# A change to a kernel

A Trainium2 kernel in raw Bass. Each change is traced through the code before it is run; then its result is given, and at the end why.

## The inputs

From the reference program:

~~~python
D_MODEL = 1024
BATCH = 1
SEQ = 512
DEPTH = 1
MIX_WIDTH = D_MODEL
MOBA_WIDTH = MIX_WIDTH // 2
MOBA_HEAD_DIM = 64
MOBA_HEADS = MOBA_WIDTH // MOBA_HEAD_DIM
MOBA_BLOCK = 256
MOBA_TOPK = 3
QUERY_CHUNK = 128
GDN_WIDTH = MIX_WIDTH - MOBA_WIDTH
GDN_HEAD_DIM = 128
GDN_HEADS = GDN_WIDTH // GDN_HEAD_DIM
GDN_CONV = 4
GDN_CHUNK = 64
IN_SPLITS = (MOBA_WIDTH,) * 4 + (GDN_WIDTH,) * 4 + (GDN_HEADS, GDN_HEADS)
IN_WIDTH = sum(IN_SPLITS)
RMS_EPS = 1e-6
NEG_INF = -1e30
CHUNK = 64
EPS = 1e-6
LRU_WIDTH = D_MODEL
LRU_HEADS = 8
LRU_HEAD_DIM = LRU_WIDTH // LRU_HEADS
LRU_CONV = 4
LRU_C = 8.0
CONV_WIDTH = D_MODEL
CONV_GROUPS = 8
CONV_K = 3
N_BRANCHES = 2
IN_COLS = 2 * LRU_WIDTH + 3 * CONV_WIDTH + N_BRANCHES * D_MODEL
PEER_HEADS = 8
PEER_NKEYS = 128
PEER_N = PEER_NKEYS * PEER_NKEYS
PEER_DKEY = 256
PEER_HALF = PEER_DKEY // 2
PEER_TOPK = 16
PEER_BLOCK = 128
_drawn_inputs = setup_inputs
def setup_inputs(seed=0):
    out = dict(first_inputs(seed))
    for name, value in second_inputs(seed + 1).items():
        if name != "x":
            out[name + "_2"] = value
    return out
def setup_inputs(seed=0):
    import zlib
    import numpy as np
    out = dict(_drawn_inputs(seed))
    spreads = {}
    factors = {'norm1_g_2': 2.831,
     'conv_a_b_2': 15.427,
     'b_a_2': 64.0,
     'b_x_2': 64.0,
     'norm2_g_2': 26.392,
     'final_g_2': 8.077}
    for name, (base, spread) in spreads.items():
        noise = np.random.default_rng([zlib.crc32(name.encode()), seed]).standard_normal(out[name].shape)
        drawn = base * np.exp(spread * noise) if base else spread * noise
        out[name] = __import__('jax').numpy.asarray(drawn.astype(out[name].dtype))
    for name, factor in factors.items():
        out[name] = (out[name] * factor).astype(out[name].dtype)
    return out
~~~

## The kernel

This version passes the check below. Parts that the changes do not touch are left out, as marked.

~~~python
from contextlib import ExitStack
from itertools import groupby
import concourse.bass as bass
from concourse import mybir
F32 = mybir.dt.float32
F32R = mybir.dt.float32r
BF16 = mybir.dt.bfloat16
U32 = mybir.dt.uint32
ALU = mybir.AluOpType
ACT = mybir.ActivationFunctionType
AX_X = mybir.AxisListType.X
P = 128
T = 512
TT = T // P
D = 1024
DC = D // P
# ... lines 17 to 28 left out
L_HEADS = 8
# ... lines 30 to 46 left out
    def value(self):
        return self.done + self.n if self.i is None else self.i * self.per + (self.done + self.n)
    def add(self, ins):
        self.n += 1
        ins.then_inc(self.sem, 1)
    def wait(self):
        self.eng.wait_ge(self.sem, self.value())
    def __call__(self, ins):
        self.add(ins)
        self.wait()
    def end(self):
        assert self.i is None or self.n == self.per, (self.n, self.per)
def after(count):
    return count + 1
class Kit:
    def __init__(self, nc, ctx):
        self.nc, self.ctx, self.used, self.over = nc, ctx, [], []
    def sb(self, name, shape, dt=F32, ctx=None, side=None):
        return (ctx or self.ctx).enter_context(self.nc.sbuf_tensor(name, shape, dt, side=side))
    def sem(self, name):
        self.used.append(self.nc.alloc_semaphore(name=name))
        return self.used[-1]
    def credit(self):
        engines = (self.nc.sync, self.nc.scalar, self.nc.vector, self.nc.tensor)
        for n, sem in enumerate(self.used):
            engines[n % len(engines)].sem_inc(sem, 1)
        self.begin()
    def begin(self):
        self.nc.all_engine_barrier()
        for _, group in groupby(enumerate(self.over), lambda at: at[1].num - at[0]):
            nums = [sem.num for _, sem in group]
            self.nc.gpsimd.sem_clear(range(nums[0], nums[-1] + 1))
# ... lines 79 to 84 stand in the diff
        return [self.sem(f"{name}{i}") for i in range(n)]
def refined_rsqrt(chain, dve, out, root, square_sum, tmp, scale):
    chain(dve.tensor_scalar(square_sum, square_sum, scale, EPS, ALU.mult, ALU.add))
    chain(dve.reciprocal(out, root))
    chain(dve.tensor_tensor(tmp, out, out, ALU.mult))
    chain(dve.tensor_tensor(tmp, tmp, square_sum, ALU.mult))
    chain(dve.tensor_scalar(tmp, tmp, -0.5, 1.5, ALU.mult, ALU.add))
    chain(dve.tensor_tensor(out, out, tmp, ALU.mult))
class NormAndTurn:
    def __init__(self, nc, k, tag, out, weight, xs, stat, rooted=False):
        self.k, self.out, self.w0, self.xs, self.stat, self.rooted = k, out, COLS[weight][0], xs, stat, rooted
        self.vec, self.sq, self.root, self.scaled, self.turned, self.his, self.los = (
            k.sem(f"{tag}_{n}") for n in ("vec", "sq", "root", "scaled", "turned", "hi", "lo"))
    def squares(self, act, x_in=None):
        k, stat = self.k, self.stat
        for t in range(TT):
            if x_in is not None:
                act.wait_ge(x_in[t], 16)
            act.activation(self.xs[t], k.xh[:, t, :], ACT.Square, accum_out=stat[:, t:t + 1]).then_inc(self.sq, 1)
        act.wait_ge(self.sq, TT)
        act.activation(stat[:, TT:2 * TT], stat[:, 0:TT], ACT.Sqrt, scale=1.0 / D, bias=k.eps[:, 0:1]).then_inc(self.root, 1)
    def highs(self, act):
        k = self.k
        for c in range(DC):
            act.wait_ge(self.turned, c + 1)
            act.activation(self.out[0][:, c, :], k.ps[c][:, :], ACT.Copy, scale=k.cols[:, self.w0 + c:self.w0 + c + 1]
                           ).then_inc(self.his, 1)
    def scale(self, dve):
        k, stat = self.k, self.stat
        if not self.rooted:
            dve.wait_ge(self.root, 1)
        refined_rsqrt(Chain(dve, self.vec), dve, stat[:, 2 * TT:3 * TT], stat[:, TT:2 * TT], stat[:, 0:TT],
# ... lines 117 to 127 left out
    def tensor(self, pe):
        k = self.k
        for t in range(TT):
            pe.wait_ge(self.scaled, t + 1)
            for c in range(DC):
                mm = pe.transpose(k.ps[c][:, t * P:(t + 1) * P], self.xs[t][:, c * P:(c + 1) * P], k.ident[:, :])
# ... lines 134 to 137 left out
def project_first(nc, k, io, src, w8, proj, gates, z_raw):
# ... lines 139 to 146 left out
    with ExitStack() as st:
# ... lines 148 to 158 left out
        acc_done, silu_done, squared, summed, rooted, unit = (
            k.sems(f"p_{n}", 2) for n in ("acc_done", "silu_done", "squared", "summed", "rooted", "unit"))
# ... lines 161 to 192 left out
        with nc.Block() as block:
# ... lines 194 to 212 left out
            def _(pool):
                pool.memset(k.ident[:, :], 0.0).then_inc(ident_zero, 1)
                pool.wait_ge(ident_zero, 1)
                pool.affine_select(out=k.ident[:, :], in_=k.ident[:, :], compare_op=ALU.not_equal, fill=1.0,
# ... lines 217 to 235 left out
            def _(pe):
# ... lines 237 to 239 left out
                pe.transpose(k.ps[6][:, 0:n_first], rows[0][0:n_first, :], k.ident[0:n_first, 0:n_first]).then_inc(rows_turned, 1)
                pe.transpose(k.ps[7][:, 0:n_rest], rows[1][0:n_rest, :], k.ident[0:n_rest, 0:n_rest]).then_inc(rows_turned, 1)
# ... lines 242 to 261 left out
                def turn_gates():
                    pe.wait_ge(ba_kept, after(1))
                    for t in range(TT):
                        mm = pe.transpose(k.ps[5][:, t * BA:(t + 1) * BA], ba_t[:, t * P:(t + 1) * P], k.ident[0:BA, 0:BA])
                    mm.then_inc(w8_product, 1)
                def body(i, convolved, square, scaled):
                    for n in range(step):
# ... lines 269 to 284 left out
                        if n == 0 and scaled:
                            for h in range(2):
                                pe.wait_ge(ba_kept, after(2))
                                pe.wait_ge(squared[h], after(i - 1))
                                pe.wait_ge(rooted[h], after(i - 2))
# ... lines 290 to 292 left out
            def _(act):
# ... lines 294 to 324 left out
                def body(i, convolved, square, scaled):
                    for n in range(step):
# ... lines 327 to 342 left out
                        if n == 1 and scaled:
                            for h in range(2):
                                act.wait_ge(summed[h], after(i - 1))
                                act.wait_ge(unit[h], after(i * 2 - 4))
                                act.activation(root[h][:, :], k.ps[4 + h][:, :], ACT.Sqrt, bias=k.eps[:, 0:1]).then_inc(rooted[h], 1)
# ... lines 348 to 356 left out
            def _(dve):
# ... lines 358 to 385 left out
                def body(i, convolved, square, scaled):
# ... lines 387 to 396 left out
                    if scaled:
                        for h in range(2):
                            dve.wait_ge(rooted[h], after(i - 1))
# ... lines 400 to 435 left out
def attention(nc, k, io, xt, raw, proj, mixed):
# ... lines 437 to 441 left out
    with ExitStack() as st:
# ... lines 443 to 464 left out
        with nc.Block() as block:
# ... lines 466 to 480 left out
            def _(pe):
                for t in range(TT):
                    for j in range(4):
                        mm = pe.transpose(k.ps[t][:, j * P:(j + 1) * P], proj[:, V0 + j, t * P:(t + 1) * P], k.ident[:, :])
# ... lines 485 to 494 left out
                def turn(i, n):
# ... lines 496 to 498 left out
                    for kt in range(qt + 1):
                        mm = pe.transpose(k.ps[2 + n % 2][:, kt * P:(kt + 1) * P], probs[:, n % 3, kt * P:(kt + 1) * P], k.ident[:, :])
                    mm.then_inc(turned, 1)
                def weigh(i, n):
                    p, b, qt = steps[n]
                    pe.wait_ge(kept_t, after(i * n_steps + n + 1))
                    pe.wait_ge(normed, before(i, n, 2))
                    for kt in range(qt + 1):
                        mm = pe.matmul(k.ps[4 + n % 2][:, 0:A_DH], probs_t[:, n % 2, kt * P:(kt + 1) * P],
                                       vtok[:, kt, bass.ds(i * (2 * P) + p * P + b * A_DH, A_DH)], start=(kt == 0), stop=(kt == qt))
                    mm.then_inc(weighted, 1)
                def project(i, n, part):
                    q, r = n // quarters, n % quarters
                    if r == 0:
                        return
                    j, b = z_of(i, q), z_of(i, q) % 2
                    if r == 1 and part == 0:
                        pe.wait_ge(w_lo[b], after(j // 2 + 1))
                        pe.wait_ge(z_kept, after(j))
                    at = (r - 1) * 8 + part * 4
                    for m in range(at, at + 4):
                        c, (w, x) = m // 3, ((whi, hi), (whi, lo), (wlo, hi))[m % 3]
                        mm = pe.matmul(k.ps[7][:, :], w[b][:, c, :], x[:, c, :], start=(m == 0), stop=(m == 3 * DC - 1))
                    if r == quarters - 1 and part == 1:
                        mm.then_inc(z_product, 1)
                for i in range(halves):
                    score(i, 0)
                    score(i, 1)
                    turn(i, 0)
                    for n in range(n_steps):
                        if n % 2 == 0 and n + 2 < n_steps:
                            score(i, n + 2)
                            score(i, n + 3)
                        project(i, n, 0)
                        if n + 1 < n_steps:
# ... lines 534 to 539 stand in the diff
                    ins = dve.memset(slopes[:, h:h + 1], 2.0 ** -(h + 1))
                ins.then_inc(slopes_made, 1)
                dve.wait_ge(slopes_made, after(1))
                dve.wait_ge(dist_made, after(2))
                for t in range(TT):
                    dve.wait_ge(v_turned, after(t + 1))
                    dve.tensor_copy(vtok[:, t, :], k.ps[t][:, :]).then_inc(v_kept, 1)
                def normalise(i, n):
                    p, b, qt = steps[n]
                    dve.wait_ge(exped, after(i * n_steps + n + 1))
                    dve.wait_ge(weighted, after(i * n_steps + n + 1))
                    chain(dve.reciprocal(stat[:, 3, n:n + 1], stat[:, 2, n:n + 1]))
                    dve.tensor_scalar(mixed[:, qt, bass.ds(i * (2 * P) + p * P + b * A_DH, A_DH)], k.ps[4 + n % 2][:, 0:A_DH],
                                      stat[:, 3, n:n + 1], None, ALU.mult).then_inc(normed, 1)
                def low(j):
                    dve.wait_ge(w_hi[j % 2], after(j // 2 + 1))
                    dve.tensor_tensor(wlo[j % 2][:, :, :], raw[j % 2][:, :, :], whi[j % 2][:, :, :].bitcast(F32), ALU.subtract
                                      ).then_inc(w_lo[j % 2], 1)
                low(0)
                for i in range(halves):
                    chain = Chain(dve, vec, i, 2 * n_steps, done=1)
                    dve.wait_ge(scored, after(i * n_steps))
                    for p in range(2):
                        dve.tensor_scalar(qs[p][:, :], proj[:, i * 2 + (Q0 + p), :], A_DH ** -0.5, None, ALU.mult
                                          ).then_inc(pair_ready, 1)
                        dve.tensor_copy(ks[p][:, :], proj[:, i * 2 + (K0 + p), :]).then_inc(pair_ready, 1)
                    for n, (p, b, qt) in enumerate(steps):
                        w = (qt + 1) * P
                        dve.wait_ge(scored, after(i * n_steps + n + 1))
                        dve.wait_ge(exped, before(i, n, 3))
                        dve.scalar_tensor_tensor(out=logits[:, n % 3, 0:w], in0=dist[:, T - w:T],
                                                 scalar=slopes[:, bass.ds(i * 4 + (2 * p + b), 1)], in1=score_bank[n % 3][:, 0:w],
                                                 op0=ALU.mult, op1=ALU.add).then_inc(logits_made, 1)
# ... lines 573 to 614 left out
def delta_prepare(nc, k, qkv, gates, kept):
# ... lines 616 to 618 left out
    with ExitStack() as st:
# ... lines 620 to 630 left out
        with nc.Block() as block:
            @block.vector
            def _(dve):
                with dve.Fori(0, TT // 2) as i:
# ... lines 635 to 667 left out
                    for a in range(2):
                        dve.wait_ge(s["ot_done"][a], after(i * LEVELS + 1))
                        dve.wait_ge(s["dm_ready"][a], after(i * last))
                        for h in range(H):
                            dve.tensor_tensor(mt[a][:, h, :], k.ident[:, :], ot[a][:, 0, h, :], ALU.subtract
# ... lines 673 to 726 left out
            def _(pe):
                with pe.Fori(0, TT // 2) as i:
# ... lines 729 to 738 left out
                    for a in range(2):
# ... lines 740 to 746 left out
                        mm.then_inc(s["qk_ready"][a], 1)
                        pe.wait_ge(s["gc_kept"][a], after(i * 2 + 2))
                        for h in range(H):
                            mm = pe.transpose(b3[:, h, :], kst[a][:, h, :], k.ident[:, :])
                        mm.then_inc(s["k_turned"][a], 1)
                        pe.wait_ge(s["k_kept"][a], after(i * H + H))
                        for h in range(H):
                            mm = pe.transpose(b3[:, h, :], vst[a][:, h, :], k.ident[:, :])
                        mm.then_inc(s["v_turned"][a], 1)
                    for a in range(2):
                        b0 = heads(k.ps[4 * a][:, :])
                        pe.wait_ge(s["mt_done"][a], after(i * MT + H))
                        pe.wait_ge(s["diff"][a], after(i * H + H))
                        for h in range(H):
                            mm = pe.transpose(b0[:, h, :], mt[a][:, h, :], k.ident[:, :])
                        mm.then_inc(s["m_turned"][a], 1)
                    for lv in range(1, LEVELS):
                        for a in range(2):
                            b0 = heads(k.ps[4 * a][:, :])
                            pe.wait_ge(s["m_done"][a], after(i * last + lv))
                            pe.wait_ge(s["ot_done"][a], after(i * LEVELS + lv + 1))
                            for h in range(H):
                                mm = pe.matmul(b0[:, h, :], ot[a][:, lv, h, :], m[a][:, h, :], start=True, stop=True)
                            mm.then_inc(s["x_ready"][a], 1)
                        for a in range(2):
                            b1, b2 = (heads(k.ps[4 * a + n][:, :]) for n in (1, 2))
                            pe.wait_ge(s["x_kept"][a], after(i * last + lv))
                            pe.wait_ge(s["mt_done"][a], after(i * MT + (H + lv - 1)))
                            if lv == 1:
                                pe.wait_ge(s["at_done"][a], after(i * H + H))
                                pe.wait_ge(s["intra_done"][a], after(i + 1))
                            for h in range(H):
                                if lv < last:
# ... lines 780 to 785 stand in the diff
    heads = lambda ap: ap.rearrange("p (h n) -> p h n", h=H)
    with ExitStack() as st:
        S = k.sb("s_S", [P, H, P], ctx=st)
        z, vn = (k.sb(f"s_{n}", [P, H, P], ctx=st) for n in ("z", "vn"))
        neg = k.sb("s_neg", [P, TT, H], ctx=st)
        ks, qs, tz, intra, upd, z_done, vn_done, o_kept, o_done, s_done, neg_done = (
            k.sem(f"s_{n}") for n in ("ks", "qs", "tz", "intra", "upd", "z_done", "vn_done", "o_kept", "o_done", "s_done", "neg_done"))
        b = [heads(k.ps[n][:, :]) for n in range(5)]
        k.begin()
        with nc.Block() as block:
            @block.tensor
            def _(pe):
                for c in range(TT):
                    tok = slice(c * P, (c + 1) * P)
                    if c:
                        pe.wait_ge(s_done, 1 + c * H)
                        for h in range(H):
                            mm = pe.matmul(b[0][:, h, :], qkv[:, H + h, tok], S[:, h, :], start=True, stop=True)
                        mm.then_inc(ks, 1)
                        pe.wait_ge(o_done, c * H - H)
                        for h in range(H):
                            mm = pe.matmul(b[1][:, h, :], qkv[:, h, tok], S[:, h, :], start=True, stop=True)
                        mm.then_inc(qs, 1)
                        pe.wait_ge(z_done, c * H)
                    for h in range(H):
                        src = z[:, h, :] if c else kept["v"][:, 0, h, :]
                        mm = pe.matmul(b[2][:, h, :], kept["inv"][:, c, h, :], src, start=True, stop=True)
                    mm.then_inc(tz, 1)
                    pe.wait_ge(vn_done, (c + 1) * H)
                    if c < TT - 1:
                        for h in range(H):
                            mm = pe.matmul(b[4][:, h, :], kept["kdec"][:, c, h, :], vn[:, h, :], start=True, stop=True)
                        mm.then_inc(upd, 1)
                    if c:
                        pe.wait_ge(o_kept, c)
# ... lines 821 to 826 stand in the diff
                dve.tensor_scalar(neg[:, :, :], kept["rates"][:, :, 0, :], -1.0, None, ALU.mult).then_inc(neg_done, 1)
                dve.wait_ge(neg_done, 1)
                dve.wait_ge(s_done, 1)
                for c in range(TT):
                    if c:
                        dve.wait_ge(ks, c)
                        dve.wait_ge(tz, c)
                        for h in range(H):
                            dve.scalar_tensor_tensor(out=z[:, h, :], in0=b[0][:, h, :], scalar=neg[:, c, h:h + 1],
                                                     in1=kept["v"][:, c, h, :], op0=ALU.mult, op1=ALU.add).then_inc(z_done, 1)
                    dve.wait_ge(tz, c + 1)
                    if c:
                        dve.wait_ge(intra, c)
                    for h in range(H):
                        dve.tensor_scalar(vn[:, h, :], b[2][:, h, :], beta[:, c, h:h + 1], None, ALU.mult).then_inc(vn_done, 1)
                    if c < TT - 1:
                        dve.wait_ge(upd, c + 1)
                        if c:
                            dve.wait_ge(qs, c)
                        for h in range(H):
                            dve.scalar_tensor_tensor(out=S[:, h, :], in0=S[:, h, :], scalar=kept["rates"][:, c, 1, h:h + 1],
                                                     in1=b[4][:, h, :], op0=ALU.mult, op1=ALU.add).then_inc(s_done, 1)
                    if c:
                        dve.wait_ge(o_kept, c + 1)
                        for h in range(H):
                            dve.scalar_tensor_tensor(out=o[:, c, h * P:(h + 1) * P], in0=b[1][:, h, :],
                                                     scalar=kept["rates"][:, c, 0, h:h + 1], in1=o[:, c, h * P:(h + 1) * P],
                                                     op0=ALU.mult, op1=ALU.add).then_inc(o_done, 1)
            @block.scalar
            def _(act):
                for c in range(TT):
                    act.wait_ge(intra, c + 1)
                    act.activation(o[:, c, :], k.ps[3][:, :], ACT.Copy).then_inc(o_kept, 1)
def gate_and_turn(nc, k, io, mixed, proj, out, raw):
    hi, lo = out
    H, half = G_HEADS, A_HEADS * A_DH
    with ExitStack() as st:
# ... lines 864 to 867 left out
        names = ("w_in", "raw_in", "sq_done", "summed", "rooted", "vec", "scaled", "gated", "turned", "m32_done", "hi_done", "lo_done")
        s = {n: k.sem(f"m_{n}") for n in names}
        k.begin()
        with nc.Block() as block:
# ... lines 872 to 878 left out
            def _(act):
# ... lines 880 to 883 left out
                act.activation(stat[:, 1, :], stat[:, 0, :], ACT.Sqrt, scale=1.0 / P, bias=k.eps[:, 0:1]).then_inc(s["rooted"], 1)
                for z in (Z0, DZ0):
                    for c in range(4):
                        act.activation(proj[:, z + c, :], proj[:, z + c, :], ACT.Silu).then_inc(s["gated"], 1)
                for c in range(DC):
                    act.wait_ge(s["m32_done"], c + 1)
                    act.activation(hi[:, c, :], m32[:, c % 2, :], ACT.Copy).then_inc(s["hi_done"], 1)
            @block.vector
            def _(dve):
                for t in range(TT):
                    dve.wait_ge(s["sq_done"], t + 1)
                    dve.tensor_reduce(stat[:, 0, t * H:(t + 1) * H], sq[:, t, :, :], AX_X, ALU.add).then_inc(s["summed"], 1)
                dve.wait_ge(s["rooted"], 1)
                refined_rsqrt(Chain(dve, s["vec"]), dve, stat[:, 2, :], stat[:, 1, :], stat[:, 0, :], stat[:, 3, :], 1.0 / P)
                for t in range(TT):
                    for h in range(H):
                        v = mixed[:, t, half + h * P:half + (h + 1) * P]
                        dve.tensor_scalar(v, v, stat[:, 2, t * H + h:t * H + h + 1], None, ALU.mult).then_inc(s["scaled"], 1)
                dve.wait_ge(s["w_in"], 16)
                def gate(c):
                    if c == DC:
                        return
                    z = Z0 + c if c < 4 else DZ0 + c - 4
                    dve.wait_ge(s["turned"], c + 1)
                    dve.wait_ge(s["gated"], c + 1)
                    if c >= 2:
                        dve.wait_ge(s["lo_done"], c - 1)
                    dve.scalar_tensor_tensor(out=m32[:, c % 2, :], in0=k.ps[c][:, :], scalar=1.0 if c < 4 else norm_w[:, 0:1],
                                             in1=proj[:, z, :], op0=ALU.mult, op1=ALU.mult).then_inc(s["m32_done"], 1)
                gate(0)
                for c in range(DC):
                    gate(c + 1)
                    dve.wait_ge(s["hi_done"], c + 1)
                    dve.tensor_tensor(lo[:, c, :], m32[:, c % 2, :], hi[:, c, :].bitcast(F32), ALU.subtract).then_inc(s["lo_done"], 1)
            @block.tensor
# ... lines 919 to 928 stand in the diff
        whi, wlo = ahead or ([k.sb(f"{tag}_{n}{b}", [P, D], F32R, ctx=st) for b in range(2)] for n in ("whi", "wlo"))
        split_from = 2 if ahead else 0
        warm = k.sb(f"{tag}_warm", [P, 1], ctx=st)
        raw_in, w_hi, w_lo = k.sems(f"{tag}_raw_in", 2), k.sems(f"{tag}_w_hi", 2), k.sems(f"{tag}_w_lo", 2)
        used, summed, next_in, total_squared, total = (
            k.sem(f"{tag}_{n}") for n in ("used", "summed", "next_in", "total_squared", "total"))
        squares = k.sb(f"{tag}_squares", [P, 2, D], ctx=st)
        if post is not None:
            stat = k.sb(f"{tag}_stat", [P, 5, TT], ctx=st)
            halves = k.sb(f"{tag}_halves", [P, TT, 2], ctx=st)
            post_w = k.sb(f"{tag}_post_w", [P, D], ctx=st)
            junk = k.sb(f"{tag}_junk", [P, 2, T], ctx=st)
            normed = k.sb(f"{tag}_normed", [P, 2, T], ctx=st)
            post_in, sq_done, sums_done, rooted, vec, normed_done = (
                k.sem(f"{tag}_{n}") for n in ("post_in", "sq_done", "sums_done", "rooted", "vec", "normed_done"))
        k.begin()
        with nc.Block() as block:
            @block.sync
            def _(sp):
                if post is not None:
                    sp.dma_start(post_w[:, :], post.partition_broadcast(P)).then_inc(post_in, 16)
                for c in range(2, DC):
                    if c - 2 >= split_from:
                        sp.wait_ge(w_lo[c % 2], (c - split_from) // 2)
                    sp.dma_start(raw[c % 2][:, :], weight[c * P:(c + 1) * P, :]).then_inc(raw_in[c % 2], 16)
                for to, part in next_loads:
                    sp.dma_start(to, part).then_inc(next_in, 16)
                if next_loads:
                    sp.wait_ge(next_in, 16 * len(next_loads))
            @block.vector
            def _(dve):
                for c in range(split_from, DC):
# ... lines 961 to 967 left out
                if post is None:
                    for n in range(2 * TT):
                        t, f = n // 2, slice(n % 2 * T, n % 2 * T + T)
                        dve.wait_ge(summed, n + 1)
                        dve.tensor_tensor(k.xh[:, t, f], k.xh[:, t, f], k.ps[n][:, :], ALU.add).then_inc(total, 1)
                    return
                chain = Chain(dve, vec)
                dve.wait_ge(sq_done, 2 * TT)
                dve.tensor_tensor(stat[:, 0, :], halves[:, :, 0], halves[:, :, 1], ALU.add).then_inc(sums_done, 1)
                dve.wait_ge(rooted, 1)
                refined_rsqrt(chain, dve, stat[:, 2, :], stat[:, 1, :], stat[:, 0, :], stat[:, 3, :], 1.0 / D)
                dve.wait_ge(post_in, 16)
                for n in range(2 * TT):
                    t, f = n // 2, slice(n % 2 * T, n % 2 * T + T)
                    if n >= 2:
                        dve.wait_ge(total, n - 1)
                    dve.scalar_tensor_tensor(out=normed[:, n % 2, :], in0=k.ps[n][:, :], scalar=stat[:, 2, t:t + 1],
                                             in1=post_w[:, f], op0=ALU.mult, op1=ALU.mult).then_inc(normed_done, 1)
                    dve.wait_ge(normed_done, n + 1)
                    dve.tensor_tensor(k.xh[:, t, f], k.xh[:, t, f], normed[:, n % 2, :], ALU.add).then_inc(total, 1)
            @block.tensor
            def _(pe):
                for c in range(DC):
                    b = c % 2
                    if c >= split_from:
                        pe.wait_ge(w_lo[b], (c - split_from) // 2 + 1)
                    for n in range(2 * TT):
                        t, f = n // 2, slice(n % 2 * T, n % 2 * T + T)
                        for x, w in ((hi, whi), (hi, wlo), (lo, whi)):
                            mm = pe.matmul(k.ps[n][:, :], x[:, c, t * P:(t + 1) * P], w[b][:, f],
                                           start=(c == 0 and x is hi and w is whi), stop=(c == DC - 1 and x is lo))
                        if c == DC - 1:
# ... lines 1000 to 1005 stand in the diff
                if post is not None:
                    for n in range(2 * TT):
                        act.wait_ge(summed, n + 1)
                        if n >= 2:
                            act.wait_ge(sq_done, n - 1)
                        act.activation(junk[:, n % 2, :], k.ps[n][:, :], ACT.Square,
                                       accum_out=halves[:, n // 2, n % 2:n % 2 + 1]).then_inc(sq_done, 1)
                    act.wait_ge(sums_done, 1)
                    act.activation(stat[:, 1, :], stat[:, 0, :], ACT.Sqrt, scale=1.0 / D, bias=k.eps[:, 0:1]).then_inc(rooted, 1)
                for t in range(TT):
                    act.wait_ge(total, 2 * t + 2)
                    if t >= 2:
                        act.wait_ge(total_squared, t - 1)
                    act.activation(squares[:, t % 2, :], k.xh[:, t, :], ACT.Square, accum_out=stat_next[:, t:t + 1]
                                   ).then_inc(total_squared, 1)
                act.wait_ge(total_squared, TT)
                act.activation(stat_next[:, TT:2 * TT], stat_next[:, 0:TT], ACT.Sqrt, scale=1.0 / D, bias=k.eps[:, 0:1])
XA, VB, CB, BB, GA, MA, MB = range(7)
W_COLUMNS = {XA: 0, GA: 1, VB: 2, BB: 3, CB: 4, MA: 5, MB: 6}
ATANH_TERMS = 9
def mixers(nc, k, io, src, out, raw, split_to, out_raw):
    hi, lo = src
    mhi, mlo = out
    w_dram = io["w_in_2"][0].rearrange("(c p) n -> p c n", p=P)
    last = L_HEADS - 1
    with ExitStack() as st:
        whi, wlo = split_to
        w_gate = k.sb("x_w_gate", [P, 2, P], ctx=st)
        work = k.sb("x_work", [P, 15, T], ctx=st)
        xc, r, ig, tau, den, e, a, mult, h, ge, vb, cv, yb, sa, sb_ = (work[:, n, :] for n in range(15))
        rate = k.sb("x_rate", [P, 4, L_HEADS], ctx=st)
        raw_in, w_hi, w_lo, product = (k.sems(f"x_{n}", 7) for n in ("raw_in", "w_hi", "w_lo", "product"))
        names = ("gate_in", "rate_act", "rate_done", "xc_done", "r_ready", "i_ready", "r_done", "i_done", "tau_done",
                 "sqrt_in", "mult_done", "vb_kept", "ge_done", "sa_done", "sb_done", "m_done", "hi_done", "lo_done", "vec", "cv_done", "bb_done", "out_hi")
        s = {n: k.sem(f"x_{n}") for n in names}
        lam0, nl = COLS["lam"]
        col = lambda name, i, j=0, per=L_HEADS: k.cols[:, bass.ds(i + (COLS[name][0] + j * per), 1)]
# ... lines 1043 to 1045 left out
        norm = NormAndTurn(nc, k, "x_norm", src, "norm1",
                           [work[:, 2 * t:2 * t + 2, :].rearrange("p a n -> p (a n)") for t in range(TT)], k.norm_stat, rooted=True)
        with nc.Block() as block:
            @block.sync
            def _(sp):
# ... lines 1051 to 1062 left out
                with sp.Fori(1, L_HEADS) as i:
# ... lines 1064 to 1068 left out
            def _(dve):
# ... lines 1070 to 1097 left out
                def split_out(c, n):
                    flat = lambda ap: ap[:, :, :].rearrange("p c n -> p (c n)")
                    dve.wait_ge(w_out_in, after(32))
                    dve.wait_ge(product[n], after(L_HEADS))
# ... lines 1102 to 1104 left out
                def head(i, more):
# ... lines 1106 to 1122 left out
                    dve.tensor_tensor(cv[:, :], vb[:, :], k.ps[2][:, :], ALU.mult).then_inc(s["cv_done"], 1)
                    dve.wait_ge(s["cv_done"], after(i + 1))
# ... lines 1125 to 1163 left out
                    assert chain.n == VEC, chain.n
                with dve.Fori(0, last) as i:
                    head(i, True)
                head(last, False)
            @block.tensor
            def _(pe):
                def section(i, n, first=False):
                    pe.wait_ge(w_lo[n], after(i + 1))
                    for c in range(DC):
                        if first:
                            norm.low_ready(pe, c)
                        for w, x in ((whi, hi), (whi, lo), (wlo, hi)):
                            mm = pe.matmul(k.ps[n][:, :], w[n][:, c, :], x[:, c, :], start=(c == 0 and w is whi and x is hi),
                                           stop=(c == DC - 1 and w is wlo))
                    mm.then_inc(product[n], 1)
                def sections(i, first=False):
                    pe.wait_ge(s["i_done"], after(i))
                    section(i, XA, first)
                    pe.wait_ge(s["vb_kept"], after(i))
                    section(i, VB)
                    pe.wait_ge(s["cv_done"], after(i))
                    section(i, CB)
                    pe.wait_ge(s["bb_done"], after(i))
                    section(i, BB)
                    pe.wait_ge(s["gate_in"], after(i * 32 + 32))
                    pe.wait_ge(s["xc_done"], after(i + 1))
                    pe.wait_ge(s["r_done"], after(i))
                    pe.matmul(k.ps[7][:, :], w_gate[:, 0, :], xc[:, :], start=True, stop=True).then_inc(s["r_ready"], 1)
                    pe.matmul(k.ps[0][:, :], w_gate[:, 1, :], xc[:, :], start=True, stop=True).then_inc(s["i_ready"], 1)
                    pe.wait_ge(s["ge_done"], after(i))
                    section(i, GA)
                    pe.wait_ge(s["sa_done"], after(i))
# ... lines 1196 to 1205 stand in the diff
                act.wait_ge(s["rate_act"], after(1))
                act.activation(rate[:, 0, :], rate[:, 3, :], ACT.Exp, scale=-1.0).then_inc(s["rate_act"], 1)
                norm.highs(act)
                act.wait_ge(s["rate_done"], after(4 + 1 + 2 * (ATANH_TERMS - 2) + 5))
                with act.Fori(0, L_HEADS) as i:
                    act.wait_ge(product[VB], after(i + 1))
                    act.wait_ge(s["cv_done"], after(i))
                    act.activation(vb[:, :], k.ps[1][:, :], ACT.Copy).then_inc(s["vb_kept"], 1)
                    act.wait_ge(s["r_ready"], after(i + 1))
                    act.activation(r[:, :], k.ps[7][:, :], ACT.Sigmoid, bias=col("b_a", i)).then_inc(s["r_done"], 1)
                    act.wait_ge(s["i_ready"], after(i + 1))
                    act.activation(ig[:, :], k.ps[0][:, :], ACT.Sigmoid, bias=col("b_x", i)).then_inc(s["i_done"], 1)
                    act.wait_ge(s["r_done"], after(i + 1))
                    act.activation(tau[:, :], r[:, :], ACT.Tanh, scale=rate[:, 3, bass.ds(i, 1)]).then_inc(s["tau_done"], 1)
                    act.wait_ge(s["sqrt_in"], after(i + 1))
                    act.activation(mult[:, :], den[:, :], ACT.Sqrt, scale=-1.0).then_inc(s["mult_done"], 1)
                    act.wait_ge(product[GA], after(i + 1))
                    act.activation(ge[:, :], k.ps[4][:, :], ACT.Gelu_apprx_tanh).then_inc(s["ge_done"], 1)
                    act.wait_ge(product[MA], after(i + 1))
                    act.activation(sa[:, :], k.ps[5][:, :], ACT.Sigmoid).then_inc(s["sa_done"], 1)
                    act.wait_ge(product[MB], after(i + 1))
                    act.activation(sb_[:, :], k.ps[6][:, :], ACT.Sigmoid).then_inc(s["sb_done"], 1)
                    act.wait_ge(s["m_done"], after(i + 1))
                    act.activation(mhi[:, i, :], h[:, :], ACT.Copy).then_inc(s["hi_done"], 1)
def choose_experts(nc, k, io, src, raw, chosen, rows, residual, acts):
    H, K, LOW = PEER_HEADS, TOPK, -3.0e38
    hi, lo = src
    keys = io["peer_subkeys_2"][0].rearrange("h s n c -> n (h s) c")
    w_dram = io["peer_wq_2"][0].rearrange("(c p) n -> p c n", p=P)
    steps = 4
    per = GROUPS // steps
    heads = H // steps
# ... lines 1238 to 1240 left out
    with ExitStack() as st:
# ... lines 1242 to 1254 left out
        total = k.sb("k_total", [P, 2, steps, pairs], ctx=st)
# ... lines 1256 to 1288 left out
        norm = NormAndTurn(nc, k, "k_norm", src, "norm2", xs, k.norm_stat, rooted=True)
        with nc.Block() as block:
# ... lines 1291 to 1300 left out
                def load(e):
                    if e >= EARLY:
                        return
                    if e >= 2:
                        sp.wait_ge(u_turned, after(e - 1))
                    sp.dma_start(u_raw[e % 2], u_dram[:, e, :]).then_inc(u_in[e % 2], 16)
                sp.wait_ge(w_lo[2], after(2))
                for e in range(4):
                    load(e)
                for e in range(EARLY):
                    sp.wait_ge(u_made, after(e + 1))
                    sp.dma_start(acts[e], u_act[e % 4][:, 0:DENSE]).then_inc(u_out[e % 4], 16)
                    load(e + 4)
                sp.wait_ge(s["residual_out"], after(16))
                for n in range(4):
                    sp.wait_ge(u_out[n], after(16 * (EARLY // 4)))
            @block.tensor
            def _(pe):
                def queries(pair, half, n, first=False):
                    b = 2 * half + n // 2
                    if n % 2 == 0:
                        pe.wait_ge(w_lo[b], after(pair + 1))
                    for c in range(DC):
                        if first:
                            norm.low_ready(pe, c)
                        for w, x in ((whi, hi), (whi, lo), (wlo, hi)):
                            mm = pe.matmul(k.ps[n][:, :], w[b][:, c, n % 2 * P:(n % 2 + 1) * P], x[:, c, :],
                                           start=(c == 0 and w is whi and x is hi), stop=(c == DC - 1 and w is wlo))
                    return mm
                def scores(i, n):
                    pe.wait_ge(q_kept[n], after(i + 1))
                    for t in range(TT):
# ... lines 1333 to 1338 stand in the diff
                pe.wait_ge(s["keys_in"], after(16))
                for g in range(GROUPS):
                    mm = pe.transpose(k.ps[4 + g // 4][:, g % 4 * P:(g % 4 + 1) * P], sc[1][:, g, :], k.ident[:, :])
                    if g % 4 == 3:
                        mm.then_inc(s["keys_turned"], 1)
                for i in range(steps):
                    for n in range(per):
                        if i or n:
                            pe.wait_ge(q_kept[n], after(i))
                            queries(i // 2, i % 2, n).then_inc(product[n], 1)
                        if n == 1:
                            pe.wait_ge(s["sc_kept"], after(i * 4 + 4))
                        if n:
                            scores(i, n - 1)
                    scores(i, per - 1)
                def turn(e):
                    if e >= EARLY:
                        return
                    pe.wait_ge(u_in[e % 2], after(16 * (e // 2 + 1)))
                    if e:
                        pe.wait_ge(u_copied, after(4 * e))
                    else:
                        pe.wait_ge(q_kept[0], after(steps))
                        pe.wait_ge(q_kept[1], after(steps))
                    for c in range(DC):
                        mm = pe.transpose(k.ps[c // 4][:, c % 4 * P:(c % 4 + 1) * P], u_raw[e % 2][:, c * P:(c + 1) * P],
                                          k.ident[:, :])
                    mm.then_inc(u_turned, 1)
                turn(0)
                turn(1)
                for e in range(EARLY):
                    turn(e + 2)
# ... lines 1371 to 1381 left out
                for t in range(LAST):
                    for n in range(3):
                        mm = pe.transpose(k.ps[t][:, n * P:(n + 1) * P],
                                          flat[:, (t * 3 + n) * P:(t * 3 + n + 1) * P], k.ident[:, :])
# ... lines 1386 to 1480 left out
            def _(dve):
# ... lines 1482 to 1558 left out
                order(dve.tensor_reduce(total[:, 0, :, :], best[:, :, :, :], AX_X, ALU.add))
                order(dve.reciprocal(total[:, 1, :, :], total[:, 0, :, :]))
                order(dve.tensor_tensor(sel[:, 2, :, :, :].rearrange("p i m a -> p (i m) a"),
                                        best[:, :, :, :].rearrange("p i m a -> p (i m) a"),
                                        total[:, 1, :, :].rearrange("p i m -> p (i m)").unsqueeze(2).to_broadcast([P, steps * pairs, K]), ALU.mult))
# ... lines 1564 to 1588 left out
def expert_products(nc, k, io, src, chosen, rows, acts, weights, spread, residual, out):
# ... lines 1590 to 1599 left out
    with ExitStack() as st:
# ... lines 1601 to 1653 left out
        gain_in, res_in, closed, added, squared, rooted, vec, done, stored = (
            k.sem(f"v_{n}") for n in ("gain_in", "res_in", "closed", "added", "squared", "rooted", "vec", "done", "stored"))
# ... lines 1656 to 1659 left out
        with nc.Block() as block:
# ... lines 1661 to 1752 left out
            def _(pe):
                def turn(n, u):
# ... lines 1755 to 1757 left out
                    for f in range(2):
                        for c in range(4 * f, 4 * f + 4):
                            mm = pe.transpose(k.ps[2 * b + f][:, c % 4 * P:(c % 4 + 1) * P], raw[b][:, c * P:(c + 1) * P], k.ident[:, :])
# ... lines 1761 to 1820 left out
            def _(dve):
# ... lines 1822 to 1922 left out
                for i, t in enumerate(order):
                    if i + 1 < TT:
                        add(i + 1)
                    dve.wait_ge(rooted, i + 1)
                    total, root, inverse, tmp = (stat[:, n, t:t + 1] for n in range(4))
                    refined_rsqrt(chain, dve, inverse, root, total, tmp, 1.0 / D)
# ... lines 1929 to 1935 left out
            def _(act):
# ... lines 1937 to 1988 left out
                for i, t in enumerate(order):
# ... lines 1990 to 1997 left out
                    act.activation(stat[:, 1, t:t + 1], stat[:, 0, t:t + 1], ACT.Sqrt, scale=1.0 / D, bias=k.eps[:, 0:1]
                                   ).then_inc(rooted, 1)
def build(nc, io, out):
    with ExitStack() as ctx:
        k = Kit(nc, ctx)
        k.ps = [ctx.enter_context(nc.psum_tensor(f"bank{b}", [P, T], F32)) for b in range(8)]
        k.ident = k.sb("ident", [P, P])
# ... lines 2005 to 2097 left out
~~~

## The check

Each version is built for the chip and then run in the instruction-level simulator with its race detector on. The run must end, and the outputs must be finite and agree with the reference within bounds. A version can fail by a data race, a semaphore race, a deadlock, NaN or inf, wrong values, a read of memory that it has not written, or a refusal by the build. The simulator fills memory that was never written with NaN and refuses most reads of bytes that still belong to an earlier tile. The race detector takes semaphore waits and drains, with what follows from them, as order. Queue order serves between TensorE's matmuls and transposes, except in the row-tile case below; on another engine it does not order a compute instruction's write after an earlier compute instruction's read, whatever the distance. It also counts as data races, when nothing orders them, two engines on one PSUM bank and 32-partition quadrant, reads included; two matmuls from different row tiles of one tiling mode into one bank and quadrant; and two Pool instructions in which different Q7 cores both read or both write the same 16 partitions, the cores being counted from each operand's start partition. A wait on an engine's compute instruction covers its earlier compute instructions. Most reads of SBUF or PSUM bytes last written under another tensor's name are refused, padding included.

## Change 1, to the kernel above

~~~diff
--- before.py
+++ after.py
@@ -79,6 +79,9 @@
         for sem in self.over:
             self.nc.release_semaphore(sem)
         self.over = []
+    def keep_clock(self, pe, bank, n):
+        for _ in range(n):
+            pe.matmul(self.ps[bank][:, 0:P], self.ident[:, :], self.ident[:, :], start=True, stop=True)
     def end_stage(self):
         self.over, self.used = self.over + self.used, []
     def sems(self, name, n):
@@ -534,6 +537,7 @@
                             turn(i, n + 1)
                         project(i, n, 1)
                         weigh(i, n)
+                k.keep_clock(pe, 0, 12)
             @block.vector
             def _(dve):
                 for h in range(A_HEADS):
@@ -780,6 +784,7 @@
                                     pe.matmul(b1[:, h, :], mt[a][:, h, :], x[a][:, h, :], start=True, stop=True)
                                 mm = pe.matmul(b2[:, h, :], x[a][:, h, :], mt[a][:, h, :], start=True, stop=True)
                             mm.then_inc(s["dm_ready"][a], 1)
+                k.keep_clock(pe, 0, 10)
 def delta_scan(nc, k, gates, kept, qkv, o):
     beta, _ = gates
     H = G_HEADS
@@ -821,6 +826,7 @@
                     for h in range(H):
                         mm = pe.matmul(b[3][:, h, :], kept["intra"][:, c, h, :], vn[:, h, :], start=True, stop=True)
                     mm.then_inc(intra, 1)
+                k.keep_clock(pe, 5, 8)
             @block.vector
             def _(dve):
                 dve.memset(S[:, :, :], 0.0).then_inc(s_done, 1)
@@ -919,10 +925,14 @@
             def _(pe):
                 for c in range(DC):
                     if c == DC // 2:
+                        pe.wait_ge(s["rooted"], 1)
+                        k.keep_clock(pe, DC - 1, 8)
                         pe.wait_ge(s["scaled"], TT * H)
                     for t in range(TT):
                         mm = pe.transpose(k.ps[c][:, t * P:(t + 1) * P], mixed[:, t, c * P:(c + 1) * P], k.ident[:, :])
                     mm.then_inc(s["turned"], 1)
+                pe.wait_ge(s["m32_done"], 5)
+                k.keep_clock(pe, 0, 14)
 def project_out(nc, k, tag, weight, src, raw, stat_next, post=None, next_loads=(), ahead=None):
     hi, lo = src
     with ExitStack() as st:
@@ -1000,6 +1010,8 @@
                             mm.then_inc(summed, 1)
                     if c < DC - 1:
                         mm.then_inc(used, 1)
+                pe.wait_ge(total, 2 * TT - 3)
+                k.keep_clock(pe, 0, 12)
             @block.scalar
             def _(act):
                 act.activation(warm[:, :], k.eps[:, :], ACT.Sqrt)
@@ -1196,10 +1208,13 @@
                     section(i, MA)
                     pe.wait_ge(s["sb_done"], after(i))
                     section(i, MB)
+                k.keep_clock(pe, DC - 1, 6)
                 norm.tensor(pe)
                 sections(0, True)
                 with pe.Fori(1, L_HEADS) as i:
                     sections(i)
+                pe.wait_ge(s["cv_done"], after(L_HEADS))
+                k.keep_clock(pe, 2, 14)
             @block.scalar
             def _(act):
                 act.activation(rate[:, 3, :], k.cols[:, lam0:lam0 + nl], ACT.Abs).then_inc(s["rate_act"], 1)
@@ -1333,6 +1348,7 @@
                         mm = pe.matmul(k.ps[4 + t][:, n * P:(n + 1) * P], qt[:, n, t * P:(t + 1) * P],
                                        kt[:, i * per + n, :], start=True, stop=True)
                     mm.then_inc(scored[n], 1)
+                k.keep_clock(pe, DC - 1, 6)
                 norm.tensor(pe)
                 pe.wait_ge(q_kept[0], after(0))
                 queries(0, 0, 0, True).then_inc(product[0], 1)
~~~

### Trace

1. Hunks in order.
 - `keep_clock` (Kit): n fp32 matmuls, `ident` against `ident`, into `self.ps[bank][:, 0:P]`, start and stop set, no semaphore.
 - attention: 12 into bank 0 after the `halves` loop.
 - delta_prepare: 10 into bank 0, at the indentation of `with pe.Fori`, so after the loop.
 - delta_scan: 8 into bank 5 after the `c` loop.
 - gate_and_turn: at c = 4, wait `rooted` ≥ 1 and 8 into bank 7; after the loop, wait `m32_done` ≥ 5 and 14 into bank 0.
 - project_out: wait `total` ≥ 2*TT-3 = 5, 12 into bank 0.
 - mixers: 6 into bank 7 before `norm.tensor`; at the end wait `cv_done` ≥ after(8) = 9, 14 into bank 2.
 - choose_experts: 6 into bank 7 before `norm.tensor`.

2. The helper's operands. `k.ident = k.sb("ident", [P, P])` is F32 in SBUF and `k.ps` are [P, 512] F32 banks, both set in `build`. The output is 128 columns × 4 = 512 bytes of a 2 KiB bank, and stationary and moving are 128×128. Contraction is 128 rows, so the whole array is one tile and repeated writes within a call come from the same row tile; TensorE order covers them. `ident` is written in project_first by `pool.memset` and `affine_select`, a stage before every caller. The legality question closes here. What remains is, for each call, whether another engine still reads the bank, and whether data still wanted is wiped.

3. What about the tail calls, whose last matmul increments nothing? The next stage begins with `self.nc.all_engine_barrier()`. Moreover the next stages' printed first uses of these banks come from PE itself (transposes or matmuls), and readers wait on PE increments issued later. The Trainium skill's PSUM page says matmuls start and complete in program order, so a later PE increment covers the filler. Filler left in a bank is also harmless to sums: the printed groups open with `start=` on their first matmul.

4. attention, bank 0. Early users: V transposes into `ps[t]`, t = 0..3, copied by DVE under `v_kept`. In the loop, `turn` uses banks 2 and 3, `weigh` 4 and 5, `project` 7. `score_bank` is defined in a left-out line; bank 0 is plausibly in it. Could DVE still be reading a score? The reader is `scalar_tensor_tensor(... in1=score_bank[n % 3] ...)`, which increments `logits_made`. The last PE step is `weigh(i, n_steps-1)`, waiting `kept_t ≥ after(i * n_steps + n + 1)`. `kept_t` follows the transpose of `probs` for that n, which holds the exponentials of the logits for that n; DVE produced those in order after all earlier score reads. So with i at its last value, every score read is behind PE's wait. What may still run is `normalise` reading bank 4 or 5 and the keeping of bank 7, neither of them bank 0. No conflict.

5. delta_prepare, bank 0. It is `b0` for a = 0: `ps[4 * a]`. Among its writers in an iteration are the `mt` transposes (`m_turned`) and, for lv = 1..last, the `x_ready` matmuls. At lv = 1 PE waits `m_done ≥ after(i*last + 1)` before overwriting. At lv = last the second inner loop waits `x_kept[0] ≥ after(i*last + last)` before the b2 matmuls. On the final trip, i = TT//2 - 1 = 1, that is after(2*last): the last copy out of bank 0. After that only `b2` (bank 2 or 6) is still being read through `dm_ready`. The filler follows that wait on the same queue, so bank 0 is idle.

6. delta_scan, bank 5. `b = [heads(k.ps[n][:, :]) for n in range(5)]` uses banks 0 to 4, ACT reads `k.ps[3]`, DVE reads b[0], b[1], b[2], b[4]. Bank 5 was last touched in delta_prepare for a = 1, behind the barrier of `k.begin()`. Nobody touches it here.

7. gate_and_turn, middle call. Can the wait on `rooted` stall for ever? `rooted` comes from one ACT Sqrt on `stat[:, 0, :]`, which DVE's `tensor_reduce` fills after `sq_done`. Neither printed part needs PE's transposes 4..7; DVE reaches its first `turned` wait only in `gate(0)`, after `rooted`. Producers of `sq` are in left-out lines, but `sq_done` precedes `scaled`, for which PE already waited at this very point: DVE itself executes `dve.wait_ge(s["rooted"], 1)` before any `scaled` increment. The new wait is therefore implied by the old one, and no cycle can be new. The value is 1 with a single increment, and the stage opens with `k.begin()`, without credit.
 Bank 7: transposes for c = 7 come later on PE; its reader `gate(7)` waits `turned ≥ 8`, and filler adds nothing to `turned`. The transposes cover all four 128-column parts, so filler is overwritten.

8. gate_and_turn, tail. Bank 0 is read only by `gate(0)`: `in0=k.ps[c][:, :]`, incrementing `m32_done`. The count 5 is gate(4); DVE alone increments, so gate(0) has finished. At that moment DVE may read banks 5, 6 or 7, not 0. Reachability: gate(4) needs `turned` 5, `gated` 5, `lo_done` 3; PE has already issued all eight `turned` increments. The wait ends.

9. project_out. Is bank 0 read by two engines when `post` is given? ACT's Square reads `k.ps[n]` and DVE's `scalar_tensor_tensor` reads it too. DVE's second pass starts after `rooted`, which ACT gives after `sums_done`, given after `sq_done ≥ 2*TT`, so all ACT reads precede any `total`. `total` = 5 means n = 0..4 added; bank 0 was read at n = 0, earlier in DVE's queue. With `post is None`, n = 0's `tensor_tensor` reads bank 0 and carries the first `total` itself. ACT then reads `k.xh` and no PSUM bank. `total` reaches 8, and every `summed` increment it needs was issued in the c = DC-1 trip above. Both forms hold.

10. mixers, head call. Bank 7 first: the stage's barrier is behind, the next PE instructions are `norm.tensor`, writing all of `ps[7]` before `turned` lets `highs` read it at c = 7. Filler is overwritten in time.

11. mixers, tail call. `cv_done` starts at 1 by the `after` convention and DVE's `tensor_tensor(cv, vb, k.ps[2])` adds one per head: value 9 after head(last), which is unconditional on `more` at its indentation. So after(8) = 9 is exactly the final value, not one beyond. Does it follow the last bank 2 read? The increment is on the reading instruction. CB = 2 is the bank's section. Left-out head lines cannot be inspected, but the loop's own `pe.wait_ge(s["cv_done"], after(i))` before `section(i, CB)` is the printed release of that bank, and the new wait is the same for i = 8. DVE's last head needs products PE has already issued, and `split_out` waits `product[n] ≥ after(L_HEADS)`, also issued. Nothing behind the wait feeds it.

12. choose_experts. The call stands at `norm.tensor`'s level, outside `scores`. Bank 7 gets the norm transposes next; key transposes and scores use banks 4 to 7 later, behind PE order. Same closure as step 10.

13. Semaphore hygiene. Four new waits, on `rooted`, `m32_done`, `total`, `cv_done`, each fed by one engine inside its stage's Block. Clears happen in `begin` after the barrier PE joins, so each wait precedes its clear.

14. Weighing. No step left an open access. The riskiest are attention's unguarded bank 0, closed by `weigh`'s wait on `kept_t`, and the mixers' bank 2, closed by `after(L_HEADS)` on the reading instruction. Left-out lines leave a small residue. The forecast is a pass.

Verdict before the run: it passes the check (chance of passing: 94 in 100).

### Result

The version passed the check. It also gave the right result on a Trainium2 chip.

## Why change 1 passed

A near version failed with a data race:

~~~text
PsumBankConflict: PSUM bank conflict (core 0): PE WRITE(bank7) and the earlier Activation READ(bank7) both use PSUM bank 7, partitions 0-31, and nothing orders them: the earlier instruction is Activation instruction #351 and engine PE is only synchronized with Activation instructions through #349.
Prior Instruction I-5359 : ACT Activation out=[dt.float32@x_work_set+512:[[7680, 128], [1, 512]]] in=[dt.float32@bank7_set:[[512, 128], [1, 512]], dt.float32@cols_set:R[Activation_tmp_5357][[160, 128], [1, 1]], 1, 0] func=ActivationFunctionType.Sigmoid  update:S[x_r_done]++1
[cut]
~~~

From that version to this one:

~~~diff
--- before.py
+++ after.py
@@ -1214,5 +1214,6 @@
                 with pe.Fori(1, L_HEADS) as i:
                     sections(i)
-                k.keep_clock(pe, 7, 14)
+                pe.wait_ge(s["cv_done"], after(L_HEADS))
+                k.keep_clock(pe, 2, 14)
             @block.scalar
             def _(act):
~~~

The weakest place is the tail of `mixers`. After `sections(i)` for the last head PE has waited, for bank 7, only for the release of the head before: `pe.wait_ge(s["r_done"], after(i))` with i = 7 asks for 8, while the last head's Sigmoid brings `r_done` to 9. The near version put 14 matmuls into bank 7 there. Its message names the Activation Sigmoid reading `bank7_set`, updating `S[x_r_done]`, #351, with PE synchronized only through #349. That is the last head's read of bank 7, which nothing orders before the filler.

This version fills bank 2 instead, after `pe.wait_ge(s["cv_done"], after(L_HEADS))`, value 9. `cv_done` starts at 1 and rises once per head, on the very `tensor_tensor` that reads `k.ps[2]`, so 9 means the eighth read has completed. The products behind that read are issued before the wait, so it can end.

The deciding rule comes from the message and the Trainium skill's PSUM page: two engines on one bank and quadrant, reads included, need a semaphore. The tails in banks 0 of `gate_and_turn` and `project_out` rest likewise on counts of DVE's reading or later instructions, `m32_done` 5 and `total` 5. This version also ran correctly on the chip.

The trace in hindsight. Step 11 decided it: it recounted `cv_done` to 9, saw that the increment sits on the instruction reading bank 2, and found nothing behind the wait feeding it. Steps 8 and 9 recount correctly too: `m32_done` 5 is gate(4), and `total` 5 covers n = 0 to 4. Step 4 rested on left-out lines for `score_bank` and for the chain from logits to `kept_t`; step 5 rested on the unprinted reader behind `x_kept`. Steps 10 and 12 took the barrier before their stages from left-out lines. The pass agrees with these readings, though it does not show those lines.

To carry over. When filler matmuls are added after a loop, check that PE has waited for the last trip's reader of the chosen bank: an in-loop wait of the form `after(i)` releases only the trip before.
